# Four-layer network: mixed attention, gated feed-forward, retention, recurrence and routed experts

A Trainium2 kernel in Tile, and a series of changes to it. Each change is traced through the code, then its result is given.

The kernel keeps 256 tokens of width 1024 in SBUF as `self.x` and adds each layer's mixer and feed-forward or expert output to it. Weights arrive by DMA into a ring of `raw` tiles, and for the dense items and `ff_a`, `split_w` divides each into high parts `h`, written by ScalarE, and remainders `l`, written by VectorE, so that TensorE forms each product with these weights from three F32R matmuls into PSUM. `experts` multiplies by its `raw` tiles directly. `interleave` fetches the weights of one dense item ahead of its use and advances the attention generators by one yield per step, before that step's dense item runs. `ff_a` computes blocks of 256 hidden units with `up` and feeds them to the down projection some blocks later through `H`. Tile derives waits from the order of reads and writes in the code and from the slots of each tag.

## The inputs

The reference program's inputs, by name, type and shape:

~~~text
x: float32 [1, 256, 1024]
ln1_g: float32 [2, 1024]
w_in: float32 [2, 1024, 2724]
fgate_b: float32 [2, 4]
lam_q1: float32 [2, 64]
lam_k1: float32 [2, 64]
lam_q2: float32 [2, 64]
lam_k2: float32 [2, 64]
diff_norm_g: float32 [2, 128]
q_norm_g: float32 [2, 256]
w_uq: float32 [2, 256, 384]
kv_norm_g: float32 [2, 128]
w_ukv: float32 [2, 128, 512]
w_o: float32 [2, 1024, 1024]
ln2_g: float32 [2, 1024]
w_up: float32 [2, 1024, 5632]
conv_w: float32 [2, 3, 5632]
conv_b: float32 [2, 5632]
w_down: float32 [2, 2816, 1024]
final_g: float32 [1024]
norm1_g_2: float32 [2, 1024]
w_in_2: float32 [2, 1024, 4608]
ret_norm_g_2: float32 [2, 512]
hgrn_norm_g_2: float32 [2, 512]
w_out_2: float32 [2, 1024, 1024]
lower_bounds_2: float32 [2, 512]
norm2_g_2: float32 [2, 1024]
w_router_2: float32 [2, 1024, 16]
w_gate_2: float32 [2, 16, 1024, 1024]
w_up_2: float32 [2, 16, 1024, 1024]
w_down_2: float32 [2, 16, 1024, 1024]
final_norm_g_2: float32 [1024]
~~~

## The kernel

This version passes the check below. Parts that the changes do not touch are left out, as marked.

~~~python
import math
from contextlib import ExitStack
import numpy as np
import concourse.bass as bass
import concourse.tile as tile
from concourse import mybir
from concourse._compat import with_exitstack
F32 = mybir.dt.float32
F32R = mybir.dt.float32r
U8 = mybir.dt.uint8
AF = mybir.ActivationFunctionType
OP = mybir.AluOpType
AX = mybir.AxisListType
PSUM = bass.MemoryType.PSUM
T = 256
D = 1024
KD = D // 128
DFF = 2816
NEG = -1e30
EPS = 1e-6
BIG = 3.0e38
R_LN1, R_LN2, R_DIFF, R_QN, R_KVN = 0, 16, 32, 34, 38
R_N1, R_N2, R_RET, R_HGRN, R_LB = 40, 56, 72, 80, 88
N_ROWS = 96
# ... lines 25 to 58 left out
def halves(n=2):
    return [(slice(i * 128, i * 128 + 128)) for i in range(n)]
def interleave(dense, chain):
    active, step, ready = [], 0, None
    chain = list(chain)
    if dense:
        ready = dense[0][0]()
    while step < len(dense) or active or chain:
        active = [g() for n, g in chain if n == step] + active
        chain = [(n, g) for n, g in chain if n > step]
        active = [g for g in active if next(g, StopIteration) is not StopIteration]
        if step < len(dense):
            now = ready
            if step + 1 < len(dense):
                ready = dense[step + 1][0]()
            dense[step][1](now)
        step += 1
class Net:
    def __init__(self, ctx, tc, a):
        self.ctx, self.tc, self.nc, self.a = ctx, tc, tc.nc, a
        self.C = self.pool(ctx, "consts")
        self.S = self.pool(ctx, "small", 8)
        self.pa = self.pool(ctx, "pacc", 4, space=PSUM)
        self.pm = self.pool(ctx, "pmm", 4, space=PSUM)
        self.n = 0
    def pool(self, ctx, name, bufs=1, **kw):
        return ctx.enter_context(self.tc.tile_pool(name=name, bufs=bufs, reuse_waits="tile", **kw))
    def nm(self, s):
        self.n += 1
        return f"{s}_{self.n}"
    def til(self, P, shape, tag, bufs=1, dt=F32):
        return P.tile(shape, dt, tag=tag, name=self.nm(tag), bufs=bufs)
    def acc(self):
        return self.pa.tile([128, 512], F32, tag="acc", name=self.nm("acc"))
    def mm(self):
        return self.pm.tile([128, 512], F32, tag="mm", name=self.nm("mm"))
    def small(self, n, tag="sm"):
        return self.S.tile([128, n], F32, tag=f"{tag}{n}", name=self.nm("sm"))
    def col(self, r):
        return self.pc[:, r:r + 1]
    def ring(self, ctx, name, size, **kw):
        self.RAW, self.ring_size, self.ring_next = self.pool(ctx, name, **kw), size, 0
    def raw(self, src, kc, n):
        t = self.RAW.tile([128, kc, n], F32, tag=f"raw{self.ring_next % self.ring_size}", name=self.nm("raw"))
        self.ring_next += 1
        self.nc.sync.dma_start(t, src)
        return t
    def split_w(self, src, kc, n):
        nc = self.nc
        raw = self.raw(src, kc, n)
        u = kc // 2
        parts = []
        for i in range(2):
            h, l = (self.W.tile([128, u, n], F32R, tag=f"w{(self.w_next + j) % self.w_size}", name=self.nm("w" + "hl"[j]))
                    for j in range(2))
            self.w_next += 2
            r = raw[:, i * u:i * u + u]
            nc.scalar.copy(h, r)
            nc.vector.tensor_sub(l, r, h.bitcast(F32))
            parts.append((h, l))
        return lambda k: (parts[k // u][0][:, k % u], parts[k // u][1][:, k % u])
    def split_x(self, h, l, src, scale=None):
        nc = self.nc
        if scale is None:
            nc.scalar.copy(h, src)
            nc.vector.tensor_sub(l, src, h.bitcast(F32))
        else:
            nc.scalar.activation(h, src, AF.Copy, scale=scale)
            nc.vector.scalar_tensor_tensor(l, src, scale, h.bitcast(F32), OP.mult, OP.subtract)
    def mm_T(self, out, w, ft, x, kc=8):
        nc = self.nc
        for k in range(kc):
            wh, wl = w(k)
            xh, xl = x(k)
            a, b = wh[:, ft * 128:ft * 128 + 128], wl[:, ft * 128:ft * 128 + 128]
            nc.tensor.matmul(out, lhsT=a, rhs=xh, start=k == 0, stop=False)
            nc.tensor.matmul(out, lhsT=a, rhs=xl, start=False, stop=False)
            nc.tensor.matmul(out, lhsT=b, rhs=xh, start=False, stop=k == kc - 1)
    def mm_tok(self, out, x, m, w, c0, n, start, stop):
        nc = self.nc
        (wh, wl), (xh, xl) = w, x
        a, b = xh[:, m * 128:m * 128 + 128], xl[:, m * 128:m * 128 + 128]
        nc.tensor.matmul(out, lhsT=a, rhs=wh[:, c0:c0 + n], start=start, stop=False)
        nc.tensor.matmul(out, lhsT=a, rhs=wl[:, c0:c0 + n], start=False, stop=False)
        nc.tensor.matmul(out, lhsT=b, rhs=wh[:, c0:c0 + n], start=False, stop=stop)
    def item_T(self, w_in, c0, X, done):
        def run(w):
            ps = self.acc()
            for ft in range(2):
                self.mm_T(ps[:, ft * T:ft * T + T], w, ft, X)
            done(ps)
        return [(lambda: self.split_w(w_in[:, c0:c0 + 256].rearrange("(k p) c -> p k c", p=128), 8, 256), run)]
    def items_tok(self, w_in, c0, n, X, done):
        acc = []
        def item(kk):
            def run(w):
                if kk == 0:
                    acc.extend(self.acc() for m in range(2))
                for k in range(4):
                    for m in range(2):
                        self.mm_tok(acc[m][:, :n], X(kk * 4 + k), m, w(k), 0, n, kk + k == 0, kk * 4 + k == 7)
                if kk == 1:
                    done(acc)
            return (lambda: self.split_w(w_in[kk * 512:kk * 512 + 512, c0:c0 + n]
                                         .rearrange("(k p) c -> p k c", p=128), 4, n), run)
        return [item(0), item(1)]
    def proj_T(self, w_in, c0, X):
        out = []
        interleave(self.item_T(w_in, c0, X, out.append), [])
        return out[0]
    def proj_tok(self, w_in, c0, n, X):
        out = []
        interleave(self.items_tok(w_in, c0, n, X, out.append), [])
        return out[0]
    def rpow(self, ms, k):
        r = self.small(k)
        self.nc.gpsimd.tensor_tensor(r, ms, self.mhalf[:, :k], OP.pow)
        return r
    def token_rstd(self, m, junk):
        nc = self.nc
        ss = self.small(2, "ss")
        for n in range(2):
            c = slice(n * 512, n * 512 + 512)
            nc.scalar.activation(junk[:, c], self.x[:, m, c], AF.Square, scale=D ** -0.5, accum_out=ss[:, n:n + 1])
        ms = self.small(1)
        nc.vector.scalar_tensor_tensor(ms, ss[:, 0:1], EPS, ss[:, 1:2], OP.add, OP.add)
        return self.rpow(ms, 1)
    def token_norm(self, P):
        nc = self.nc
        xs = self.til(P, [128, 2, D], "xs")
        for m in range(2):
            r = self.token_rstd(m, xs[:, m])
            for n in range(2):
                c = slice(n * 512, n * 512 + 512)
                nc.vector.tensor_scalar(xs[:, m, c], self.x[:, m, c], r, None, OP.mult)
        return xs
    def transposed(self, xs):
        for kk in range(KD // 2):
            ps = self.mm()
            for m in range(2):
                for j in range(2):
                    k = kk * 2 + j
                    self.nc.tensor.transpose(ps[:, j * T + m * 128:j * T + m * 128 + 128],
                                             xs[:, m, k * 128:k * 128 + 128], self.ident)
            for j in range(2):
                yield kk * 2 + j, ps[:, j * T:j * T + T]
    def norm_T(self, P, row):
        xs = self.token_norm(P)
        xh = self.til(P, [128, KD, T], "xh", dt=F32R)
        xl = self.til(P, [128, KD, T], "xl", dt=F32R)
        for k, ps in self.transposed(xs):
            self.split_x(xh[:, k], xl[:, k], ps, self.col(row + k))
        return lambda k: (xh[:, k], xl[:, k])
    def setup(self):
        nc, a, C = self.nc, self.a, self.C
        self.x = C.tile([128, 2, D], F32, name="x_res")
        for m in range(2):
            nc.sync.dma_start(self.x[:, m], a["x"][0, m * 128:m * 128 + 128, :])
        self.ident = C.tile([128, 128], F32, name="ident")
        nc.sync.dma_start(self.ident, a["ident"])
        self.mhalf = C.tile([128, 8], F32, name="mhalf")
        nc.vector.memset(self.mhalf, -0.5)
        self.pc = C.tile([128, N_ROWS], F32, name="pcols")
        with ExitStack() as st:
            R = self.pool(st, "rows")
            rows = R.tile([N_ROWS, 128], F32, name="rows")
            for j, (nme, r) in enumerate((("ln1_g", R_LN1), ("ln2_g", R_LN2), ("diff_norm_g", R_DIFF),
                                          ("q_norm_g", R_QN), ("kv_norm_g", R_KVN), ("norm1_g_2", R_N1),
                                          ("norm2_g_2", R_N2), ("ret_norm_g_2", R_RET), ("hgrn_norm_g_2", R_HGRN),
                                          ("lower_bounds_2", R_LB))):
                s = a[nme].rearrange("l (k p) -> (l k) p", p=128)
                (nc.scalar if j % 2 else nc.sync).dma_start(rows[r:r + s.shape[0]], s)
            ps = self.mm()
            nc.tensor.transpose(ps[:, :N_ROWS], rows, self.ident[:N_ROWS, :N_ROWS])
            nc.vector.tensor_copy(self.pc, ps[:, :N_ROWS])
    def const(self, P, name, shape, dt=F32):
        t = P.tile(shape, dt, name=f"c_{name}")
        self.nc.sync.dma_start(t, self.a[name])
        return t
    def setup_a(self, P):
# ... lines 239 to 245 left out
        lam = P.tile([128, 2, 4, 64], F32, name="lam_in")
# ... lines 247 to 250 left out
        self.fb = P.tile([128, 2, 4], F32, name="fgate_b")
        q.dma_start(self.fb, bass.AP(tensor=fb.tensor, offset=fb.offset, ap=[[0, 128], [4, 2], [1, 4]]))
        pr = P.tile([128, 2, 2, 64], F32, name="lam_pr")
        lv = lam.rearrange("p l (a b) d -> p l a b d", b=2)
        nc.vector.tensor_tensor(pr, lv[:, :, :, 0, :], lv[:, :, :, 1, :], OP.mult)
        sm = P.tile([128, 4], F32, name="lam_s")
        nc.vector.tensor_reduce(sm, pr.rearrange("p l a d -> p (l a) d"), AX.X, OP.add)
        ex = P.tile([128, 4], F32, name="lam_e")
        nc.scalar.activation(ex, sm, AF.Exp)
        exv = ex.rearrange("p (l a) -> p l a", a=2)
        self.lam = P.tile([128, 2], F32, name="lam")
        nc.vector.tensor_sub(self.lam, exv[:, :, 0], exv[:, :, 1])
        self.dg = P.tile([128, 2], F32, name="diff_g")
# ... lines 264 to 267 left out
    def setup_conv(self, P, A):
        nc, a = self.nc, self.a
        self.cv = P.tile([128, 2, 4, 44], F32, name="conv_cols")
        ps = self.mm()
        for l in range(2):
            crow = self.X.tile([44, 4, 128], F32, tag="xs", name=self.nm("crow"))
            nc.gpsimd.dma_start(crow[:, 0:3, :], a["conv_w"][l].rearrange("w (t p) -> t w p", p=128))
            nc.gpsimd.dma_start(crow[:, 3, :], a["conv_b"][l].rearrange("(t p) -> t p", p=128))
            for j in range(4):
                c = (l * 4 + j) * 44
                nc.tensor.transpose(ps[:, c:c + 44], crow[:, j, :], self.ident[:44, :44])
        nc.vector.tensor_copy(self.cv.rearrange("p a b c -> p (a b c)"), ps[:, :352])
    def softmax(self, A, ps, bias, tag):
        nc = self.nc
        ns = self.til(A, [128, 384], "ns", 3)
        mx = self.small(2, "mx")
        p = self.til(A, [128, 384], "p" + tag, 4 if tag == "0" else 3)
        rs = self.small(2, "rs")
        for m, (c, n) in enumerate(((0, 128), (128, 256))):
            nc.vector.tensor_tensor_reduce(ns[:, c:c + n], ps[:, c:c + n], bias[:, c:c + n], -1.0, BIG,
                                           OP.add, OP.min, accum_out=mx[:, m:m + 1])
            nc.scalar.activation(p[:, c:c + n], ns[:, c:c + n], AF.Exp, bias=mx[:, m:m + 1], scale=-1.0,
                                 accum_out=rs[:, m:m + 1])
        return p, rs
    def transpose_p(self, A, p):
        nc = self.nc
        ps = self.mm()
        for b in range(3):
            nc.tensor.transpose(ps[:, b * 128:b * 128 + 128], p[:, b * 128:b * 128 + 128], self.ident)
        pt = self.til(A, [128, 384], "pt", 3)
        nc.scalar.copy(pt, ps[:, :384])
        return pt
    def mixer_a(self, i, A, CA):
        nc, a = self.nc, self.a
        w_in = a["w_in"][i]
        X = self.norm_T(self.X, R_LN1 + i * 8)
        tile_ = lambda shape, tag, bufs=1, dt=F32: self.til(A, shape, tag, bufs, dt)
        QT = ((0, 128), (128, 256))
        o_pairs = {}
        def pair(k0):
            if k0 not in o_pairs:
                o_pairs[k0] = (self.til(self.X, [128, 2, T], "oh", 3, F32R), self.til(self.X, [128, 2, T], "ol", 3, F32R))
            return o_pairs[k0]
# ... lines 311 to 317 left out
        kT = A.tile([96, 4, T], F32, tag="kT", name=self.nm("kT"))
        qT = A.tile([96, 4, T], F32, tag="qT", name=self.nm("qT"))
# ... lines 320 to 379 left out
        def to_sb(dst, scale):
            return lambda ps: nc.scalar.activation(dst.rearrange("p a b -> p (a b)"), ps, AF.Copy, scale=scale)
        def dv_in(acc):
            for m in range(2):
                nc.scalar.copy(dv[:, m], acc[m])
            if i == 0:
                self.setup_conv(CA, A)
# ... lines 387 to 389 left out
        def fv_in(acc):
            for m in range(2):
                nc.vector.tensor_copy(fv[:, m], acc[m][:, :260])
        def fqk_in(dst, scale):
            def done(ps):
                for ft in range(2):
                    for j in range(2):
                        b = slice(64 * j, 64 * j + 64)
                        nc.scalar.activation(dst[b, 2 * ft + j], ps[b, ft * T:ft * T + T], AF.Copy, scale=scale)
            return done
        def gates():
# ... lines 401 to 409 left out
            for s in range(2):
                for pr in range(2):
                    for j in range(2):
                        base, b = 64 * (1 - j), s * 2 + pr
                        nc.gpsimd.tensor_copy(wc[:, :, b, base + s], nlf[:, :, 2 * pr + j])
                        nc.gpsimd.memset(wc[0:1, 0, b, base + 1 - s:base + 2 - s], -1.0 if s == 0 else 1.0)
            yield
            for s, dst in ((0, fk), (1, fq)):
                for pr in range(2):
                    ps = self.mm()
                    for m in range(2):
                        nc.tensor.matmul(ps[:, :T], lhsT=wc[:, m, s * 2 + pr], rhs=self.tri[:, m], start=m == 0,
                                         stop=m == 1)
                    for j in range(2):
                        b = slice(64 * (1 - j), 64 * (1 - j) + 64)
                        nc.vector.tensor_copy(dst[b, 2 * pr + j], ps[b, :T])
        def attend(k0, pr, q, k, bias, v):
            hs = (2 * pr, 2 * pr + 1)
            sm = []
            for h in hs:
                ps = self.mm()
                nc.tensor.matmul(ps[:, 0:128], lhsT=q(h)[:, 0:128], rhs=k(h)[:, 0:128], start=True, stop=True)
                nc.tensor.matmul(ps[:, 128:384], lhsT=q(h)[:, 128:256], rhs=k(h), start=True, stop=True)
                sm.append(self.softmax(A, ps, bias, "0"))
            yield
            pts = []
            for p, rs in sm:
                ri = self.small(2)
                nc.vector.reciprocal(ri, rs)
                for m, (c, n) in enumerate(QT):
                    nc.vector.tensor_scalar(p[:, c:c + n], p[:, c:c + n], ri[:, m:m + 1], None, OP.mult)
                pts.append(self.transpose_p(A, p))
            yield
            po = self.mm()
            for kb in range(2):
                for j, h in enumerate(hs):
                    nc.tensor.matmul(po[64 * j:64 * j + 64, kb * 128:T], lhsT=v(kb, h),
                                     rhs=pts[j][:, 2 * kb * 128:2 * kb * 128 + T - kb * 128],
                                     start=kb == 0, stop=kb == 1, tile_position=(0, 64 * j))
            oh, ol = pair(k0)
            self.split_x(oh[:, pr], ol[:, pr], po[:, :T])
        def attend_diff(h):
            P2 = []
            for j in range(2):
                ps = self.mm()
                qT_, kT_ = dq[64 * j:64 * j + 64, h], dk[64 * j:64 * j + 64, h]
                nc.tensor.matmul(ps[:, 0:128], lhsT=qT_[:, 0:128], rhs=kT_[:, 0:128], start=True, stop=True)
                nc.tensor.matmul(ps[:, 128:384], lhsT=qT_[:, 128:256], rhs=kT_, start=True, stop=True)
                P2.append(self.softmax(A, ps, self.alibi[:, h], str(j)))
            yield
            (p1, r1), (p2, r2) = P2
            i1, i2 = self.small(2), self.small(2)
            nc.vector.reciprocal(i1, r1)
            nc.vector.reciprocal(i2, r2)
            nc.vector.tensor_scalar(i2, i2, self.lam[:, i:i + 1], None, OP.mult)
            for m, (c, n) in enumerate(QT):
                nc.vector.tensor_scalar(p2[:, c:c + n], p2[:, c:c + n], i2[:, m:m + 1], None, OP.mult)
                nc.vector.scalar_tensor_tensor(p1[:, c:c + n], p1[:, c:c + n], i1[:, m:m + 1], p2[:, c:c + n],
                                               OP.mult, OP.subtract)
            pt = self.transpose_p(A, p1)
            yield
            po = self.mm()
            v = lambda m: dv[:, m, h * 128:h * 128 + 128]
            nc.tensor.matmul(po[:, 0:128], lhsT=pt[:, 0:128], rhs=v(0), start=True, stop=True)
            nc.tensor.matmul(po[:, 128:256], lhsT=pt[:, 128:256], rhs=v(0), start=True, stop=False)
            nc.tensor.matmul(po[:, 128:256], lhsT=pt[:, 256:384], rhs=v(1), start=False, stop=True)
            ss = self.small(2, "ss")
            od = tile_([128, 2, 128], "od", 2)
            for m in range(2):
                nc.scalar.activation(od[:, m], po[:, m * 128:m * 128 + 128], AF.Square, scale=128.0 ** -0.5,
                                     accum_out=ss[:, m:m + 1])
            nc.vector.tensor_copy(od.rearrange("p a b -> p (a b)"), po[:, :T])
            ms = self.small(2)
            nc.vector.tensor_scalar(ms, ss, EPS, None, OP.add)
            r = self.rpow(ms, 2)
            yield
            for m in range(2):
                nc.vector.tensor_scalar(od[:, m], od[:, m], r[:, m:m + 1], None, OP.mult)
            ps = self.mm()
            for m in range(2):
                nc.tensor.transpose(ps[:, m * 128:m * 128 + 128], od[:, m], self.ident)
            oh, ol = pair(2 + h // 2 * 2)
            self.split_x(oh[:, h % 2], ol[:, h % 2], ps[:, :T], self.dg[:, i:i + 1])
        mla = lambda pr: attend(6, pr, lambda h: qT[:, h], lambda h: kT[:, h], self.cmask,
                                lambda m, h: vm[:, m, h * 64:h * 64 + 64])
        fox = lambda pr: attend(0, pr, lambda h: fq[:, h], lambda h: fk[:, h], self.fmask,
                                lambda m, h: fv[:, m, h * 64:h * 64 + 64])
        dense = self.items_tok(w_in, 2308, 416, X, latent_in) + self.items_tok(w_in, 1796, 512, X, dv_in)
        for half in range(2):
            hs = slice(2 * half, 2 * half + 2)
            dense += self.item_T(w_in, 772 + 256 * half, X, to_sb(dq[:, hs], 0.125))
            dense += self.item_T(w_in, 1284 + 256 * half, X, to_sb(dk[:, hs], 1.0))
        dense += self.items_tok(w_in, 512, 260, X, fv_in)
        dense += self.item_T(w_in, 0, X, fqk_in(fq, 0.125)) + self.item_T(w_in, 256, X, fqk_in(fk, 1.0))
        dense += self.items_out(a["w_o"][i], pair, (6, 2, 4, 0))
        interleave(dense, [(2, latent)] + [(6 + pr, lambda pr=pr: mla(pr)) for pr in range(2)] +
                   [(7 + h, lambda h=h: attend_diff(h)) for h in range(4)] + [(10, gates)] +
                   [(12, lambda pr=pr: fox(pr)) for pr in range(2)])
    def items_out(self, w, pair, order):
        acc = []
        def weights(k0):
            return self.split_w(w[k0 * 128:k0 * 128 + 256, :].rearrange("(k p) c -> p k c", p=128), 2, D)
        def item(j):
            last = j == len(order) - 2
            ks = order[j:] if last else order[j:j + 1]
            def run(ws):
                if j == 0:
                    acc.extend([self.acc() for n in range(2)] for m in range(2))
                self.tok_block(acc, [(pair(k0), w_) for k0, w_ in zip(ks, ws)], j == 0, last)
            return (lambda: [weights(k0) for k0 in ks], run)
        return [item(j) for j in range(len(order) - 1)]
    def tok_block(self, acc, blocks, first, last):
        nc = self.nc
        prods = [((h[:, k], l[:, k]), w(k)) for (h, l), w in blocks for k in range(2)]
        if not last:
            for j, (x, w) in enumerate(prods):
                for m in range(2):
                    for n in range(2):
                        self.mm_tok(acc[m][n], x, m, w, n * 512, 512, first and j == 0, False)
            return
        for m in range(2):
            for n in range(2):
                for j, (x, w) in enumerate(prods):
                    self.mm_tok(acc[m][n], x, m, w, n * 512, 512, False, j == len(prods) - 1)
                xv = self.x[:, m, n * 512:n * 512 + 512]
                nc.vector.tensor_add(xv, xv, acc[m][n])
    def rope_a_apply(self, A, dst, src, which, m, nh):
        nc = self.nc
        tab = self.rope_a[:, which, m]
        bc = lambda c0, n: tab[:, None, c0:c0 + n].to_broadcast([128, nh, n])
        t = self.til(A, [128, nh, 32], f"rope{nh}", 2)
        nc.vector.tensor_tensor(t[:, :, 0:16], src[:, :, 16:32], bc(32, 16), OP.mult)
        nc.vector.tensor_tensor(t[:, :, 16:32], src[:, :, 0:16], bc(48, 16), OP.mult)
        nc.vector.tensor_tensor(dst, src, bc(0, 32), OP.mult)
        nc.vector.tensor_add(dst, dst, t)
    def ff_a(self, i, A):
        nc, a = self.nc, self.a
        w_up, w_down = a["w_up"][i], a["w_down"][i]
        X = self.norm_T(self.X, R_LN2 + i * 8)
        acc = [[self.acc() for n in range(2)] for m in range(2)]
        NB, LAG = DFF // 256, 3
        def up(b):
            ps, y = [], []
            for s in range(2):
                w = self.split_w(w_up[:, s * DFF + b * 256:s * DFF + b * 256 + 256]
                                 .rearrange("(k p) c -> p k c", p=128), 8, 256)
                ps.append(self.mm())
                for j in range(2):
                    self.mm_T(ps[s][:, j * T:j * T + T], w, j, X)
                y.append(self.til(A, [128, 2, T], f"y{s}", 2))
                for j in range(2):
                    ft = s * 22 + b * 2 + j
                    cw = lambda r: self.cv[:, i, r, ft:ft + 1]
                    pj, yj = ps[s][:, j * T:j * T + T], y[s][:, j]
                    nc.scalar.activation(yj, pj, AF.Identity, bias=cw(3), scale=cw(2))
                    for d in (1, 2):
                        nc.vector.scalar_tensor_tensor(yj[:, d:], pj[:, :T - d], cw(2 - d), yj[:, d:],
                                                       OP.mult, OP.add)
            hh = self.til(A, [128, 2, T], "hh", LAG + 1, F32R)
            hl = self.til(A, [128, 2, T], "hl", LAG + 1, F32R)
            nc.scalar.activation(y[0], y[0], AF.Silu)
            nc.vector.tensor_mul(y[1], y[0], y[1])
            self.split_x(hh, hl, y[1])
            return hh, hl
        def weights(b):
            return self.split_w(w_down[b * 256:b * 256 + 256, :].rearrange("(k p) c -> p k c", p=128), 2, D)
        H = {}
        for b in range(NB):
            H[b] = up(b)
            if b >= LAG:
                self.tok_block(acc, [(H.pop(b - LAG), weights(b - LAG))], b == LAG, False)
        for b in range(NB - LAG, NB - 2):
            self.tok_block(acc, [(H.pop(b), weights(b))], False, False)
        self.tok_block(acc, [(H[b], weights(b)) for b in (NB - 2, NB - 1)], False, True)
    def final_norm(self, P, g):
        nc = self.nc
        t = self.til(P, [128, 2, D], "xs")
        nc.gpsimd.dma_start(t[:, 0], bass.AP(tensor=g.tensor, offset=g.offset, ap=[[0, 128], [1, D]]))
        for m in range(2):
            r = self.token_rstd(m, t[:, 1])
            for n in range(2):
                c = slice(n * 512, n * 512 + 512)
                nc.vector.scalar_tensor_tensor(self.x[:, m, c], self.x[:, m, c], r, t[:, 0, c], OP.mult, OP.mult)
    def setup_b(self, P):
        nc = self.nc
        self.rope_b = self.const(P, "rope_b", [128, 2, T])
        self.perm = self.const(P, "perm", [128, 128])
        self.decay = self.const(P, "decay", [128, 4, 384])
        self.iota32 = self.const(P, "iota32", [128, 32])
        self.wr = P.tile([128, 2, KD, 16], F32, name="w_router")
        for l in range(2):
            nc.sync.dma_start(self.wr[:, l], self.a["w_router_2"][l].rearrange("(k p) e -> p k e", p=128))
        self.level = P.tile([128, 7, 128], U8, name="level")
        with ExitStack() as s:
            Q = self.pool(s, "level_rows")
            nc.vector.tensor_copy(self.level, self.const(Q, "level", [128, 7, 128]))
        lb = [self.pc[:, R_LB + 4 * l:R_LB + 4 * l + 4] for l in range(2)]
        mx = self.small(4)
        nc.vector.tensor_tensor(mx, lb[0], lb[1], OP.max)
        e = P.tile([128, 2, 4], F32, name="lb_e")
# ... lines 610 to 617 left out
        self.lb = P.tile([128, 4], F32, name="lb")
        nc.vector.tensor_add(self.lb, e[:, 0], e[:, 1])
        nc.vector.tensor_sub(self.lb, self.lb, e[:, 0])
        self.omlb = P.tile([128, 4], F32, name="omlb")
        nc.vector.tensor_scalar(self.omlb, self.lb, -1.0, 1.0, OP.mult, OP.add)
    def mixer_b(self, i, A):
        nc, a = self.nc, self.a
        w_in = a["w_in_2"][i]
        X = self.norm_T(self.X, R_N1 + i * 8)
        tile_ = lambda shape, tag, bufs=1, dt=F32: self.til(A, shape, tag, bufs, dt)
        cs = 128.0 ** -0.5
        TS = halves()
        o_pairs = {}
        def pair(k0):
            if k0 not in o_pairs:
                o_pairs[k0] = (self.til(self.X, [128, 2, T], "oh", 3, F32R), self.til(self.X, [128, 2, T], "ol", 3, F32R))
            return o_pairs[k0]
        ZQ, ZK = tile_([128, 2, 4, T], "ZQ"), tile_([128, 2, 4, T], "ZK")
        F = [tile_([128, 2, 4, T >> j], f"F{j % 2}") for j in range(7)]
        q2, ks = tile_([128, 4, T], "q2"), tile_([128, 4, T], "ks")
        AT = tile_([128, 2, 4, T], "AT")
        o = []
        def f_in(d, half):
            hs = slice(2 * half, 2 * half + 2)
            def done(ps):
                pv = ps.rearrange("p (h t) -> p h t", h=2)
                nc.scalar.activation(F[0][:, d, hs], pv, AF.Sigmoid)
                nc.scalar.activation(ZK[:, 1 - d, hs], pv, AF.Sigmoid, scale=-1.0)
                if i > 0:
                    for h in (2 * half, 2 * half + 1):
                        nc.vector.tensor_scalar(F[0][:, d, h], F[0][:, d, h], self.omlb[:, h:h + 1],
                                                self.lb[:, h:h + 1], OP.mult, OP.add)
                        nc.vector.tensor_scalar(ZK[:, 1 - d, h], ZK[:, 1 - d, h], self.omlb[:, h:h + 1], None,
                                                OP.mult)
            return done
        def q_in(half):
            hs = slice(2 * half, 2 * half + 2)
            def done(ps):
                sg = tile_([128, 512], "sg", 2)
                nc.scalar.activation(sg, ps, AF.Sigmoid)
                nc.gpsimd.tensor_tensor(ks[:, hs], ZK[:, 0, hs], ZK[:, 1, hs], OP.add)
                nc.vector.scalar_tensor_tensor(q2[:, hs].rearrange("p a b -> p (a b)"), ps, cs, sg, OP.mult, OP.mult)
                nc.vector.tensor_tensor(ZQ[:, :, hs], F[0][:, :, hs], q2[:, None, hs].to_broadcast([128, 2, 2, T]),
                                        OP.mult)
            return done
        def zview(z, off, n, step):
            zz = z.rearrange("p d h t -> p (d h t)")[:, off:off + 1]
            return bass.AP(tensor=zz.tensor, offset=zz.offset,
                           ap=[list(zz.ap[0]), [step + 4 * T, 2], [2 * step, n // (2 * step)], [1, step]])
        def recurrence():
            for m in range(2):
                ps = self.mm()
                for h in range(4):
                    nc.tensor.matmul(ps[:, h * 128:h * 128 + 128], lhsT=ks[:, h, TS[m]], rhs=q2[:, h, TS[m]],
                                     start=True, stop=True)
                nc.scalar.copy(AT[:, m, :, TS[m]], ps.rearrange("p (h t) -> p h t", h=4))
            for j in range(7):
                h_ = 1 << j
                iv = lambda v: v.rearrange("p (n two r) -> p two n r", two=2, r=h_)
                KC = tile_([128, 4, T], "KC", 2)
                nc.scalar.copy(iv(KC.rearrange("p h t -> p (h t)")), zview(ZK, 0, 4 * T, h_))
                for m in range(2):
                    ps = self.mm()
                    for h in range(4):
                        nc.tensor.matmul(iv(ps[:, h * 128:h * 128 + 128]), lhsT=KC[:, h, TS[m]],
                                         rhs=zview(ZQ, h * T + m * 128, 128, h_), start=True, stop=True)
                    nc.vector.copy_predicated(AT[:, m, :, TS[m]],
                                              self.level[:, None, j, :].to_broadcast([128, 4, 128]),
# ... lines 686 to 720 left out
        def recurrence_gate():
            for m in range(2):
                nc.vector.tensor_mul(o[0][:, m], o[0][:, m], val["hg"][:, m])
            yield
            for pr in range(2):
                ps = self.mm()
                oh, ol = pair(4 + 2 * pr)
                for j in range(2):
                    for m in range(2):
                        nc.tensor.transpose(ps[:, j * T + m * 128:j * T + m * 128 + 128],
                                            o[0][:, m, (2 * pr + j) * 128:(2 * pr + j) * 128 + 128], self.ident)
                    self.split_x(oh[:, j], ol[:, j], ps[:, j * T:j * T + T], self.col(R_HGRN + 4 * i + 2 * pr + j))
# ... lines 733 to 735 left out
            def done(ps):
                raw = tile_([128, 512], "sg", 2)
                nc.scalar.copy(raw, ps)
                sw = self.mm()
                nc.tensor.matmul(sw, lhsT=self.perm, rhs=raw, start=True, stop=True)
                bc = lambda r: self.rope_b[:, None, r].to_broadcast([128, 2, T])
                tmp = tile_([128, 2, T], "tmp", 2)
                nc.vector.tensor_tensor(tmp, sw.rearrange("p (h t) -> p h t", h=2), bc(1), OP.mult)
                nc.vector.tensor_tensor(dst, raw.rearrange("p (h t) -> p h t", h=2), bc(0), OP.mult)
                nc.vector.tensor_add(dst, dst, tmp)
            return done
        def copy_in(name, tag):
            def done(acc):
                dst = val[name] = tile_([128, 2, 512], tag)
                for m in range(2):
                    nc.scalar.copy(dst[:, m], acc[m])
            return done
        def silu_in(name, tag):
            def done(acc):
                dst = val[name] = tile_([128, 2, 512], tag)
                for m in range(2):
                    nc.scalar.activation(dst[:, m], acc[m], AF.Sigmoid)
                    nc.vector.tensor_mul(dst[:, m], dst[:, m], acc[m])
            return done
# ... lines 760 to 806 left out
    def experts(self, i, A):
# ... lines 808 to 810 left out
        TS = halves()
# ... lines 812 to 814 left out
        for k, ps in self.transposed(xs):
            if k % 2:
                nc.scalar.activation(xT[:, k], ps, AF.Copy, scale=gc(k))
            else:
                nc.vector.tensor_scalar(xT[:, k], ps, gc(k), None, OP.mult)
        lp = self.mm()
        for k in range(KD):
            nc.tensor.matmul(lp[0:16, :T], lhsT=wr[:, k], rhs=xT[:, k], start=k == 0, stop=k == KD - 1)
        lT = A.tile([16, T], F32, tag="wk", name=self.nm("lT"))
# ... lines 824 to 828 left out
        nmx = self.small(2, "mx")
        nc.vector.tensor_reduce(nmx, lv, AX.X, OP.max, negate=True)
        af = tile_([128, 2, 16], "af")
        rs = self.small(2, "rs")
# ... lines 833 to 840 left out
        e16 = lambda tag, n=T: A.tile([16, n], F32, tag=tag, name=self.nm(tag))
# ... lines 842 to 853 left out
        nc.vector.tensor_scalar(pos.rearrange("p m e -> p (m e)"), ps[:, :32], -1.0, None, OP.add)
        oh = self.til(self.X, [128, 2, 16, 32], "onehot", dt=F32R)
        for m in range(2):
            nc.vector.tensor_tensor(oh[:, m], self.iota32[:, None, :].to_broadcast([128, 16, 32]),
                                    pos[:, m, :, None].to_broadcast([128, 16, 32]), OP.is_equal)
        xsh = self.til(self.X, [128, 2, D], "xh", dt=F32R)
# ... lines 860 to 864 left out
        for k in range(KD):
            ps = self.mm()
            for m in range(2):
                for s, x_ in enumerate((xsh, xsl)):
                    nc.tensor.matmul(ps, lhsT=x_[:, m, k * 128:k * 128 + 128],
                                     rhs=oh[:, m].rearrange("p e s -> p (e s)"), start=m + s == 0,
                                     stop=m + s == 2)
            if k % 2:
                nc.scalar.activation(xe[:, k], ps, AF.Copy, scale=gc(k))
            else:
                nc.vector.tensor_scalar(xe[:, k], ps, gc(k), None, OP.mult)
        pa = self.til(self.X, [128, 2, 16, 32], "xs")
        for m in range(2):
            nc.vector.tensor_tensor(pa[:, m], oh[:, m].bitcast(F32), af[:, m, :, None].to_broadcast([128, 16, 32]),
                                    OP.mult)
        gt = tile_([128, 4, T], "gt")
# ... lines 881 to 885 left out
        wg, wu, wd = a["w_gate_2"][i], a["w_up_2"][i], a["w_down_2"][i]
        def product(w, rows, lhs, acc, first, last):
            tl = [self.raw(w[e0:e0 + 2, rows, :].rearrange("e p f -> p e f"), 2, 1024) for e0 in (4 * g, 4 * g + 2)]
            for n in range(2):
                for e in range(4):
                    nc.tensor.matmul(acc[n][32 * e:32 * e + 32], lhsT=lhs(e),
                                     rhs=tl[e // 2][:, e % 2, n * 512:n * 512 + 512], start=first, stop=last,
                                     tile_position=(0, 32 * e))
        for g in range(4):
            G = [self.acc() for n in range(2)]
            U = [self.acc() for n in range(2)]
            for k in range(KD):
                rows = slice(k * 128, k * 128 + 128)
                xl = lambda e: xe[:, k, (4 * g + e) * 32:(4 * g + e) * 32 + 32]
                product(wg, rows, xl, G, k == 0, k == KD - 1)
                product(wu, rows, xl, U, k == 0, k == KD - 1)
            hid = tile_([128, 1024], "hid")
            hT = tile_([128, 8, 128], "hT")
            for n in range(2):
                hv = hid[:, n * 512:n * 512 + 512]
                nc.scalar.activation(hv, G[n], AF.Sigmoid)
                nc.vector.tensor_mul(hv, hv, G[n])
                nc.vector.tensor_mul(hv, hv, U[n])
                ps = self.mm()
                for c in range(4):
                    nc.tensor.transpose(ps[:, c * 128:c * 128 + 128], hv[:, c * 128:c * 128 + 128], self.ident)
                nc.scalar.copy(hT[:, 4 * n:4 * n + 4].rearrange("p a b -> p (a b)"), ps)
            Y = [self.mm() for n in range(2)]
            for f in range(8):
                product(wd, slice(f * 128, f * 128 + 128), lambda e: hT[:, f, 32 * e:32 * e + 32], Y, f == 0, f == 7)
            ye = tile_([128, 1024], "ye")
            for n in range(2):
                nc.scalar.copy(ye[:, n * 512:n * 512 + 512], Y[n])
            for m in range(2):
                for n in range(2):
                    ps = self.mm()
                    nc.tensor.matmul(ps, lhsT=gt[:, g, TS[m]], rhs=ye[:, n * 512:n * 512 + 512], start=True, stop=True)
                    xv = self.x[:, m, n * 512:n * 512 + 512]
                    nc.vector.tensor_add(xv, xv, ps)
    def weight_pools(self, ctx, name):
        self.ring(ctx, f"raw_{name}", 3, side="right")
        self.W, self.w_size, self.w_next = self.pool(ctx, f"split_{name}", side="right"), 12, 0
    def run(self, out):
        nc = self.nc
        self.setup()
        with ExitStack() as sw:
            self.weight_pools(sw, "a")
            with ExitStack() as s:
                CA = self.pool(s, "consts_a")
                for i in range(2):
                    with ExitStack() as s2:
                        A = self.pool(s2, f"mix_a{i}")
                        self.X = self.pool(s2, f"mix_ax{i}")
                        self.mixer_a(i, A, CA)
                    with ExitStack() as s2:
                        A = self.pool(s2, f"ff_a{i}")
                        self.X = self.pool(s2, f"ff_ax{i}")
                        self.ff_a(i, A)
            s = self.ctx
            CB = self.pool(s, "consts_b")
            self.setup_b(CB)
            with ExitStack() as s2:
                self.final_norm(self.pool(s2, "norm_a"), self.a["final_g"])
            self.run_mixer_b(0)
        self.run_experts(0)
        with ExitStack() as sw:
            self.weight_pools(sw, "b")
            self.run_mixer_b(1)
        self.run_experts(1)
        with ExitStack() as s2:
            self.final_norm(self.pool(s2, "norm_b"), self.a["final_norm_g_2"])
        for m in range(2):
            nc.sync.dma_start(out[0, m * 128:m * 128 + 128], self.x[:, m])
    def run_mixer_b(self, i):
        with ExitStack() as s:
            A = self.pool(s, f"mix_b{i}")
            self.X = self.pool(s, f"mix_bx{i}")
            self.mixer_b(i, A)
    def run_experts(self, i):
        with ExitStack() as s:
            self.ring(s, f"raw_e{i}", 15)
            A = self.pool(s, f"exp_{i}")
            self.X = self.pool(s, f"exp_x{i}", side="right")
            self.experts(i, A)
@with_exitstack
def tile_kernel(ctx: ExitStack, tc: tile.TileContext, a, out):
    Net(ctx, tc, a).run(out)
_INS = ['x', 'ln1_g', 'w_in', 'fgate_b', 'lam_q1', 'lam_k1', 'lam_q2', 'lam_k2', 'diff_norm_g', 'q_norm_g', 'w_uq',
        'kv_norm_g', 'w_ukv', 'w_o', 'ln2_g', 'w_up', 'conv_w', 'conv_b', 'w_down', 'final_g', 'norm1_g_2', 'w_in_2',
        'ret_norm_g_2', 'hgrn_norm_g_2', 'w_out_2', 'lower_bounds_2', 'norm2_g_2', 'w_router_2', 'w_gate_2',
        'w_up_2', 'w_down_2', 'final_norm_g_2']
_OUT = ((1, 256, 1024), 'float32')
def kernel(**inputs):
    import concourse.bacc as _bacc
    from concourse.bass_utils import run_bass_kernel_spmd as _run
    nc = _bacc.Bacc("TRN2", target_bir_lowering=False, num_devices=1)
    arrays, args = {}, {}
    given = {name: np.ascontiguousarray(inputs[name]) for name in _INS}
    given.update(host_constants())
    for name, v in given.items():
        key = f"in_{name}_dram"
        arrays[key] = v
        args[name] = nc.dram_tensor(key, v.shape, mybir.dt.from_np(v.dtype), kind="ExternalInput").ap()
    out = nc.dram_tensor("out_0_dram", _OUT[0], mybir.dt.from_np(np.dtype(_OUT[1])), kind="ExternalOutput").ap()
    with tile.TileContext(nc, schedule_with_timeline_sim=True) as tc:
        tile_kernel(tc, args, out)
    r = _run(nc, [arrays], core_ids=[0])
    return r.results[0]["out_0_dram"]
~~~

## The check

Each version is built for the chip and then run in the instruction-level simulator with its race detector on. The run must end, and the outputs must be finite and agree with the reference within bounds. A version can fail by a data race (a PSUM bank conflict among them), a semaphore race, a deadlock, NaN or inf, wrong values, a read of memory that it has not written, or a refusal by the build. The simulator fills memory that was never written with NaN and refuses most reads of bytes that still belong to an earlier tile. Tile gives a tile its slot at its first write; tiles of one tag take their slots in the order in which the code first writes them, while other ready work may be reordered; a deadlock over slots is found when the kernel is built.

## Change 1, to the kernel above

~~~diff
--- before.py
+++ after.py
@@ -547,7 +547,7 @@
         w_up, w_down = a["w_up"][i], a["w_down"][i]
         X = self.norm_T(self.X, R_LN2 + i * 8)
         acc = [[self.acc() for n in range(2)] for m in range(2)]
-        NB, LAG = DFF // 256, 3
+        NB, LAG = DFF // 256, 2
         def up(b):
             ps, y = [], []
             for s in range(2):
@@ -578,8 +578,6 @@
             H[b] = up(b)
             if b >= LAG:
                 self.tok_block(acc, [(H.pop(b - LAG), weights(b - LAG))], b == LAG, False)
-        for b in range(NB - LAG, NB - 2):
-            self.tok_block(acc, [(H.pop(b), weights(b))], False, False)
         self.tok_block(acc, [(H[b], weights(b)) for b in (NB - 2, NB - 1)], False, True)
     def final_norm(self, P, g):
         nc = self.nc
~~~

The change lowers `LAG` in `ff_a` from 3 to 2 and deletes the loop over `range(NB - LAG, NB - 2)` that ran between the main loop and the last `tok_block`. Two things are to be checked: whether every block from 0 to `NB - 1` is accumulated into `acc` exactly once, and whether `LAG + 1` slots of `hh` and `hl` hold every block that still awaits its `tok_block`.

`DFF // 256` is 2816 / 256 = 11, so `b` runs from 0 to 10. With `LAG` of 2, `if b >= LAG` is taken for `b` of 2 to 10 and hands `tok_block` the blocks `b - LAG`, 0 to 8. The last call lists `(NB - 2, NB - 1)`, blocks 9 and 10. That makes 9 + 2 = 11 blocks, none twice. `b == LAG` holds for block 0 alone, so only its first product carries `start` in each of the four banks of `acc`. All later products add to it.

`hh` and `hl` get `LAG + 1`, which is 3 slots. When `up(b)` reaches `self.split_x(hh, hl, y[1])`, `H` still holds blocks `b - 2` and `b - 1`. Block `b - 3` was popped, and its matmuls were issued, in the trip before. With the new block three tiles are live, and the slot taken over waits only for matmuls that stand earlier in the code. The last call writes no new `hh`, so no wait for one of its slots closes a circle.

Verdict: it passes the check.

Result: the version passed the check.

## Change 2, on top of change 1

~~~diff
--- before.py
+++ after.py
@@ -109,9 +109,8 @@
         u = kc // 2
         parts = []
         for i in range(2):
-            h, l = (self.W.tile([128, u, n], F32R, tag=f"w{(self.w_next + j) % self.w_size}", name=self.nm("w" + "hl"[j]))
-                    for j in range(2))
-            self.w_next += 2
+            h = self.W.tile([128, u, n], F32R, tag="w", name=self.nm("wh"))
+            l = self.W.tile([128, u, n], F32R, tag="w", name=self.nm("wl"))
             r = raw[:, i * u:i * u + u]
             nc.scalar.copy(h, r)
             nc.vector.tensor_sub(l, r, h.bitcast(F32))
@@ -922,7 +921,7 @@
                     nc.vector.tensor_add(xv, xv, ps)
     def weight_pools(self, ctx, name):
         self.ring(ctx, f"raw_{name}", 3, side="right")
-        self.W, self.w_size, self.w_next = self.pool(ctx, f"split_{name}", side="right"), 12, 0
+        self.W = self.pool(ctx, f"split_{name}", 12, side="right")
     def run(self, out):
         nc = self.nc
         self.setup()
~~~

The change replaces the numbered `w` tags that `split_w` cycles through with one tag, `"w"`, in a pool of 12 slots, and drops `w_size` and `w_next`. Two things are to be checked: whether 12 slots cover every `h` and `l` tile alive when `interleave` fetches the two-block last item of `items_out`, and whether the first writes to `"w"`, alternating between `nc.scalar.copy` and `nc.vector.tensor_sub`, can always proceed.

Each `split_w` call makes two halves of one `h` and one `l`, so 4 tiles. In `mixer_a`, `dense` has 15 items, and `items_out` gives numbers 12 to 14. The fetch of item 14 calls `weights` twice, for 8 tiles. At step 13 `ready = dense[step + 1][0]()` stands before `dense[step][1](now)`, so item 13's 4 tiles are still unread. The matmuls of items 11 and 12 were issued in steps 11 and 12. Live tiles come to 4 + 8 = 12, which the 12 slots hold.

`nc.scalar.copy(h, r)` needs a loaded `raw` and a slot; `nc.vector.tensor_sub(l, r, h.bitcast(F32))` needs `raw`, `h` and a slot. The tag fixes the order h, l, h, l of the code. Item 14's eight tiles take over the slots of items 11 and 12, whose readers stand earlier. A `raw` tile is freed by its two copies and two subtractions. Elsewhere the numbered tags already made each tile wait for the twelfth before it, and that version passed. Every wait points backwards in the code, so no circle forms.

Verdict: it passes the check.

Result: the version passed the check.

## Change 3, on top of change 2

~~~diff
--- before.py
+++ after.py
@@ -503,33 +503,29 @@
         dense += self.items_out(a["w_o"][i], pair, (6, 2, 4, 0))
         interleave(dense, [(2, latent)] + [(6 + pr, lambda pr=pr: mla(pr)) for pr in range(2)] +
                    [(7 + h, lambda h=h: attend_diff(h)) for h in range(4)] + [(10, gates)] +
-                   [(12, lambda pr=pr: fox(pr)) for pr in range(2)])
+                   [(12 + pr, lambda pr=pr: fox(pr)) for pr in range(2)])
     def items_out(self, w, pair, order):
         acc = []
-        def weights(k0):
-            return self.split_w(w[k0 * 128:k0 * 128 + 256, :].rearrange("(k p) c -> p k c", p=128), 2, D)
-        def item(j):
-            last = j == len(order) - 2
-            ks = order[j:] if last else order[j:j + 1]
+        def item(j, k0):
             def run(ws):
                 if j == 0:
                     acc.extend([self.acc() for n in range(2)] for m in range(2))
-                self.tok_block(acc, [(pair(k0), w_) for k0, w_ in zip(ks, ws)], j == 0, last)
-            return (lambda: [weights(k0) for k0 in ks], run)
-        return [item(j) for j in range(len(order) - 1)]
-    def tok_block(self, acc, blocks, first, last):
-        nc = self.nc
-        prods = [((h[:, k], l[:, k]), w(k)) for (h, l), w in blocks for k in range(2)]
+                oh, ol = pair(k0)
+                self.tok_block(acc, lambda k: (oh[:, k], ol[:, k]), ws, j == 0, j == len(order) - 1)
+            return (lambda: self.split_w(w[k0 * 128:k0 * 128 + 256, :].rearrange("(k p) c -> p k c", p=128), 2, D), run)
+        return [item(j, k0) for j, k0 in enumerate(order)]
+    def tok_block(self, acc, X, W, first, last):
+        nc = self.nc
         if not last:
-            for j, (x, w) in enumerate(prods):
+            for k in range(2):
                 for m in range(2):
                     for n in range(2):
-                        self.mm_tok(acc[m][n], x, m, w, n * 512, 512, first and j == 0, False)
+                        self.mm_tok(acc[m][n], X(k), m, W(k), n * 512, 512, first and k == 0, False)
             return
         for m in range(2):
             for n in range(2):
-                for j, (x, w) in enumerate(prods):
-                    self.mm_tok(acc[m][n], x, m, w, n * 512, 512, False, j == len(prods) - 1)
+                for k in range(2):
+                    self.mm_tok(acc[m][n], X(k), m, W(k), n * 512, 512, False, k == 1)
                 xv = self.x[:, m, n * 512:n * 512 + 512]
                 nc.vector.tensor_add(xv, xv, acc[m][n])
     def rope_a_apply(self, A, dst, src, which, m, nh):
@@ -569,15 +565,16 @@
             nc.scalar.activation(y[0], y[0], AF.Silu)
             nc.vector.tensor_mul(y[1], y[0], y[1])
             self.split_x(hh, hl, y[1])
-            return hh, hl
-        def weights(b):
-            return self.split_w(w_down[b * 256:b * 256 + 256, :].rearrange("(k p) c -> p k c", p=128), 2, D)
+            return lambda k: (hh[:, k], hl[:, k])
+        def down(b, H):
+            w = self.split_w(w_down[b * 256:b * 256 + 256, :].rearrange("(k p) c -> p k c", p=128), 2, D)
+            self.tok_block(acc, H, w, b == 0, b == NB - 1)
         H = {}
-        for b in range(NB):
-            H[b] = up(b)
+        for b in range(NB + LAG):
+            if b < NB:
+                H[b] = up(b)
             if b >= LAG:
-                self.tok_block(acc, [(H.pop(b - LAG), weights(b - LAG))], b == LAG, False)
-        self.tok_block(acc, [(H[b], weights(b)) for b in (NB - 2, NB - 1)], False, True)
+                down(b - LAG, H.pop(b - LAG))
     def final_norm(self, P, g):
         nc = self.nc
         t = self.til(P, [128, 2, D], "xs")
~~~

The change gives each block its own item in `items_out` and its own `tok_block` call, starts the second `fox` one step later, and drains `ff_a` through `down`. Two things are to be checked: whether both `fox` chains write `pair(0)` before the item that reads it runs, and whether `down` covers every block once, with `first` and `last` on the right ones.

The items before `items_out` fill numbers 0 to 11 of `dense`, and `items_out` now gives 12 to 15 for the pairs 6, 2, 4 and 0. `attend` has two yields, so it reaches its `split_x` two steps after it starts. The `fox` chain for `pr` of 0 starts at step 12 and writes `oh[:, 0]` at 14; the one for 1 starts at 13 and writes `oh[:, 1]` at 15. `interleave` advances `active` before `dense[step][1](now)`, so both halves precede the read in item 15. `pair(0)` is the fourth pair for three slots, and `pair(6)` was read at step 12.

`NB` is 11 and `LAG` is 2, so `range(NB + LAG)` counts `b` from 0 to 12. `up` runs for 0 to 10, and `down(b - LAG, H.pop(b - LAG))` for blocks 0 to 10, each once. `b == 0` starts the banks and `b == NB - 1` marks block 10, after which `tensor_add` reads `acc`. At most three `hh` tiles are live, in three slots.

Verdict: it passes the check.

Result: the version passed the check.

## Change 4, on top of change 2

~~~diff
--- before.py
+++ after.py
@@ -503,7 +503,7 @@
         dense += self.items_out(a["w_o"][i], pair, (6, 2, 4, 0))
         interleave(dense, [(2, latent)] + [(6 + pr, lambda pr=pr: mla(pr)) for pr in range(2)] +
                    [(7 + h, lambda h=h: attend_diff(h)) for h in range(4)] + [(10, gates)] +
-                   [(12, lambda pr=pr: fox(pr)) for pr in range(2)])
+                   [(12 + pr, lambda pr=pr: fox(pr)) for pr in range(2)])
     def items_out(self, w, pair, order):
         acc = []
         def weights(k0):
~~~

The change starts the `fox` chain for `pr` of 1 at step 13 instead of step 12, leaving `items_out` as it is. Two things are to be checked: whether three slots of `oh` and `ol` suffice for the four pairs under the new order, and whether both halves of `pair(0)` are written by `split_x` before the last `items_out` item reads them.

`oh` and `ol` have 3 slots, and the pairs are first written in the order 6, 2, 4, 0, at steps 8, 10, 12 and 14. Items 12 and 13 read `pair(6)` and `pair(2)` before step 14, so `pair(0)` finds a slot that an earlier pair has left. The slots suffice.

`items_out` still gives three items, so `dense` has 15 and its last, number 14, reads `pair(4)` and `pair(0)`. `attend` has two yields. The `fox` chain for `pr` of 0 starts at 12 and writes `oh[:, 0]` at 14, ahead of `dense[step][1](now)`. The chain for 1 starts at 13, so at step 14 it only passes its second yield; its `split_x` comes at step 15, which the loop reaches because `active` is not empty.

At step 14 `tok_block` therefore passes `h[:, 1]` of `pair(0)` to `mm_tok` with no write before it. Those bytes still belong to the earlier pair in that slot. The simulator refuses such a read.

Verdict: it reads memory that it has not written, or goes out of bounds.

Result: the version read memory that it had not written, or went out of bounds.

~~~text
RuntimeError: Attempt to read data for sbuf tensor oh_308_1451 (id: 257) accessed memory that's potentially conflicting with
  - oh_162_852 (line 90, id: 148)
~~~

## Change 5, on top of change 2

~~~diff
--- before.py
+++ after.py
@@ -503,33 +503,29 @@
         dense += self.items_out(a["w_o"][i], pair, (6, 2, 4, 0))
         interleave(dense, [(2, latent)] + [(6 + pr, lambda pr=pr: mla(pr)) for pr in range(2)] +
                    [(7 + h, lambda h=h: attend_diff(h)) for h in range(4)] + [(10, gates)] +
-                   [(12, lambda pr=pr: fox(pr)) for pr in range(2)])
+                   [(12 + pr, lambda pr=pr: fox(pr)) for pr in range(2)])
     def items_out(self, w, pair, order):
         acc = []
-        def weights(k0):
-            return self.split_w(w[k0 * 128:k0 * 128 + 256, :].rearrange("(k p) c -> p k c", p=128), 2, D)
-        def item(j):
-            last = j == len(order) - 2
-            ks = order[j:] if last else order[j:j + 1]
+        def item(j, k0):
             def run(ws):
                 if j == 0:
                     acc.extend([self.acc() for n in range(2)] for m in range(2))
-                self.tok_block(acc, [(pair(k0), w_) for k0, w_ in zip(ks, ws)], j == 0, last)
-            return (lambda: [weights(k0) for k0 in ks], run)
-        return [item(j) for j in range(len(order) - 1)]
-    def tok_block(self, acc, blocks, first, last):
-        nc = self.nc
-        prods = [((h[:, k], l[:, k]), w(k)) for (h, l), w in blocks for k in range(2)]
+                oh, ol = pair(k0)
+                self.tok_block(acc, lambda k: (oh[:, k], ol[:, k]), ws, j == 0, j == len(order) - 1)
+            return (lambda: self.split_w(w[k0 * 128:k0 * 128 + 256, :].rearrange("(k p) c -> p k c", p=128), 2, D), run)
+        return [item(j, k0) for j, k0 in enumerate(order)]
+    def tok_block(self, acc, X, W, first, last):
+        nc = self.nc
         if not last:
-            for j, (x, w) in enumerate(prods):
+            for k in range(2):
                 for m in range(2):
                     for n in range(2):
-                        self.mm_tok(acc[m][n], x, m, w, n * 512, 512, first and j == 0, False)
+                        self.mm_tok(acc[m][n], X(k), m, W(k), n * 512, 512, first and k == 0, False)
             return
         for m in range(2):
             for n in range(2):
-                for j, (x, w) in enumerate(prods):
-                    self.mm_tok(acc[m][n], x, m, w, n * 512, 512, False, j == len(prods) - 1)
+                for k in range(2):
+                    self.mm_tok(acc[m][n], X(k), m, W(k), n * 512, 512, False, k == 1)
                 xv = self.x[:, m, n * 512:n * 512 + 512]
                 nc.vector.tensor_add(xv, xv, acc[m][n])
     def rope_a_apply(self, A, dst, src, which, m, nh):
@@ -569,15 +565,16 @@
             nc.scalar.activation(y[0], y[0], AF.Silu)
             nc.vector.tensor_mul(y[1], y[0], y[1])
             self.split_x(hh, hl, y[1])
-            return hh, hl
-        def weights(b):
-            return self.split_w(w_down[b * 256:b * 256 + 256, :].rearrange("(k p) c -> p k c", p=128), 2, D)
+            return lambda k: (hh[:, k], hl[:, k])
+        def down(b, H):
+            w = self.split_w(w_down[b * 256:b * 256 + 256, :].rearrange("(k p) c -> p k c", p=128), 2, D)
+            self.tok_block(acc, H, w, b == 0, b == NB - 1)
         H = {}
-        for b in range(NB):
-            H[b] = up(b)
+        for b in range(NB + LAG):
+            if b < NB:
+                H[b] = up(b)
             if b >= LAG:
-                self.tok_block(acc, [(H.pop(b - LAG), weights(b - LAG))], b == LAG, False)
-        self.tok_block(acc, [(H[b], weights(b)) for b in (NB - 2, NB - 1)], False, True)
+                down(b - LAG, H.pop(b - LAG))
     def final_norm(self, P, g):
         nc = self.nc
         t = self.til(P, [128, 2, D], "xs")
@@ -921,7 +918,7 @@
                     nc.vector.tensor_add(xv, xv, ps)
     def weight_pools(self, ctx, name):
         self.ring(ctx, f"raw_{name}", 3, side="right")
-        self.W = self.pool(ctx, f"split_{name}", 12, side="right")
+        self.W, self.w_size, self.w_next = self.pool(ctx, f"split_{name}", side="right"), 12, 0
     def run(self, out):
         nc = self.nc
         self.setup()
~~~

The change gives each block its own `items_out` item and `tok_block` call, delays the second `fox`, drains `ff_a` through `down`, and restores the earlier `self.W` line in `weight_pools`. Two things are to be checked: whether `fox` fills both halves of `pair(0)` before the item that reads them, and whether the pool in `self.W` gives the tag `"w"` enough slots for the tiles `split_w` keeps alive together.

`items_out` gives items 12 to 15, and item 15 reads `pair(0)`. `attend` reaches `split_x` two steps after its start, so the two `fox` chains, started at 12 and 13, write `oh[:, 0]` at step 14 and `oh[:, 1]` at step 15. `interleave` advances them before the item of that step runs, so both halves are there.

`def pool(self, ctx, name, bufs=1, **kw)` sets `bufs` to 1, and `self.pool(ctx, f"split_{name}", side="right")` passes none. The 12 goes only to `w_size`, which nothing reads. `split_w` gives `h` and `l` the same tag `"w"`, so one slot serves both.

In the first `split_w`, `nc.scalar.copy(h, r)` takes that slot. `nc.vector.tensor_sub(l, r, h.bitcast(F32))` is the first write of `l` and needs a slot. The slot comes free only when all readers of `h` are done, and this `tensor_sub` is one of them. It waits for itself. It also keeps its `raw` tile, so after three loads the ring of `raw0` to `raw2` is stuck as well.

Verdict: it deadlocks.

Result: the version deadlocked.

~~~text
DeadlockException: Deadlock detected!
Tile raw_57_333 (needed by I-334, InstDMACopy from kernel.py::104) is waiting for a slot of tag 'raw0' of pool 'raw_a' (bufs=1); all of that tag's slots are held by raw_33_185.
Tile raw_70_395 (needed by I-396, InstDMACopy from kernel.py::104) is waiting for a slot of tag 'raw1' of pool 'raw_a' (bufs=1); all of that tag's slots are held by raw_38_195.
Tile raw_81_464 (needed by I-465, InstDMACopy from kernel.py::104) is waiting for a slot of tag 'raw2' of pool 'raw_a' (bufs=1); all of that tag's slots are held by raw_45_231.
Tile crow_77_440 (needed by I-441, InstDMACopy from kernel.py::273) is waiting for a slot of tag 'xs' of pool 'mix_ax0' (bufs=1); all of that tag's slots are held by crow_76_433.
[cut]
~~~

## Change 6, on top of change 1

~~~diff
--- before.py
+++ after.py
@@ -547,7 +547,7 @@
         w_up, w_down = a["w_up"][i], a["w_down"][i]
         X = self.norm_T(self.X, R_LN2 + i * 8)
         acc = [[self.acc() for n in range(2)] for m in range(2)]
-        NB, LAG = DFF // 256, 2
+        NB, LAG = DFF // 256, 3
         def up(b):
             ps, y = [], []
             for s in range(2):
~~~

The change raises `LAG` in `ff_a` from 2 to 3 and leaves the main loop and the last `tok_block` over `NB - 2` and `NB - 1` as they are. Two things are to be checked: whether `LAG + 1` slots of `hh` and `hl` cover the blocks waiting in `H`, and whether every block that `up` produces reaches `acc` through some `tok_block`.

`hh` and `hl` are made with `LAG + 1`, now 4 slots. When `up(b)` writes its block, `H` holds `b - 3`, `b - 2` and `b - 1`, so four tiles are live. Block `b - 4` was popped and its matmuls were issued one trip earlier, so its slot comes free without waiting for anything later. The slots suffice and nothing hangs.

`NB` is 11, so `b` runs from 0 to 10. `if b >= LAG` is taken for `b` of 3 to 10, and `H.pop(b - LAG)` hands over blocks 0 to 7, eight in all. After the loop `H` holds 8, 9 and 10. The only call left is `self.tok_block(acc, [(H[b], weights(b)) for b in (NB - 2, NB - 1)], False, True)`, which takes 9 and 10.

The total is 8 + 2 = 10 of 11. Block 8 is computed by `up` and read by nobody: rows 2048 to 2303 of `w_down` never enter `acc`. Both passes of `ff_a` add a sum to `self.x` that lacks 256 of 2816 hidden units, and the later layers work from it.

Verdict: it gives wrong values.

Result: the version gave wrong values.

~~~text
output 0 (1, 256, 1024): relative error 8.691e-01 (under 2e-2 is asked for); farthest at (0, 149, 486): -10.594453811645508 for 4.380561828613281
~~~
